# A change to a kernel

A Trainium2 kernel in raw Bass. Each change is traced through the code before it is run; then its result is given, and at the end why.

## The inputs

From the reference program:

~~~python
D_MODEL = 1024
BATCH = 1
SEQ = 256
DEPTH = 1
N_META = 16
CONV_DIM = 512
CONV_WIDTH = 31
N_HEADS = 8
QK_NOPE_DIM = 64
QK_ROPE_DIM = 32
QK_HEAD_DIM = QK_NOPE_DIM + QK_ROPE_DIM
V_HEAD_DIM = 64
Q_LORA_RANK = 256
KV_LORA_RANK = 128
ROPE_THETA = 10000.0
Q_BLOCK = 128
N_BRANCHES = 2
N_EXPERTS = 32
TOP_K = 4
D_FF = 1024
SWIGLU_LIMIT = 7.0
SWIGLU_ALPHA = 1.702
MOE_BLOCK = 256
NORM_EPS = 1e-6
NEG_INF = -1e30
COLS_CONV = 2 * CONV_DIM
COLS_Q = Q_LORA_RANK
COLS_KV = KV_LORA_RANK + QK_ROPE_DIM
COLS_GATE = N_BRANCHES * D_MODEL
IN_COLS = COLS_CONV + COLS_Q + COLS_KV + COLS_GATE
SPLITS = (COLS_CONV, COLS_CONV + COLS_Q, COLS_CONV + COLS_Q + COLS_KV)
kernel_name = 'hybrid_meta_conv_mla_moe_layer'
_drawn_inputs = setup_inputs
def setup_inputs(seed: int = 0) -> dict:
    key = jax.random.key(seed)
    ks = jax.random.split(key, 32)
    f32 = jnp.float32
    def w(k, shape, fan_in):
        return jax.random.normal(k, shape, f32) * (fan_in ** -0.5)
    def gain(k, shape):
        return 1.0 + 0.02 * jax.random.normal(k, shape, f32)
    def bias(k, shape, s=0.02):
        return s * jax.random.normal(k, shape, f32)
    Dp = DEPTH
    return {
        'x': jax.random.normal(ks[0], (BATCH, SEQ, D_MODEL), f32),
        'meta_tokens': jax.random.normal(ks[1], (N_META, D_MODEL), f32),
        'attn_norm_w': gain(ks[2], (Dp, D_MODEL)),
        'w_in': w(ks[3], (Dp, D_MODEL, IN_COLS), D_MODEL),
        'conv_dw_w': w(ks[4], (Dp, CONV_WIDTH, CONV_DIM), CONV_WIDTH),
        'conv_dw_b': bias(ks[5], (Dp, CONV_DIM)),
        'conv_ln_w': gain(ks[6], (Dp, CONV_DIM)),
        'conv_ln_b': bias(ks[7], (Dp, CONV_DIM)),
        'conv_pw2_w': w(ks[8], (Dp, CONV_DIM, D_MODEL), CONV_DIM),
        'q_a_norm_w': gain(ks[9], (Dp, Q_LORA_RANK)),
        'w_q_b': w(ks[10], (Dp, Q_LORA_RANK, N_HEADS * QK_HEAD_DIM), Q_LORA_RANK),
        'kv_a_norm_w': gain(ks[11], (Dp, KV_LORA_RANK)),
        'w_kv_b': w(ks[12], (Dp, KV_LORA_RANK, N_HEADS * (QK_NOPE_DIM + V_HEAD_DIM)), KV_LORA_RANK),
        'q_norm_w': gain(ks[13], (Dp, QK_HEAD_DIM)),
        'k_norm_w': gain(ks[14], (Dp, QK_HEAD_DIM)),
        'w_o_mla': w(ks[15], (Dp, N_HEADS * V_HEAD_DIM, D_MODEL), N_HEADS * V_HEAD_DIM),
        'gate_b': bias(ks[16], (Dp, COLS_GATE)),
        'w_out': w(ks[17], (Dp, D_MODEL, D_MODEL), D_MODEL),
        'ffn_norm_w': gain(ks[18], (Dp, D_MODEL)),
        'router_w': w(ks[19], (Dp, D_MODEL, N_EXPERTS), D_MODEL),
        'router_b': bias(ks[20], (Dp, N_EXPERTS), 0.01),
        'w_gate_up': w(ks[21], (Dp, N_EXPERTS, D_MODEL, 2 * D_FF), D_MODEL),
        'b_gate_up': bias(ks[22], (Dp, N_EXPERTS, 2 * D_FF)),
        'w_down': w(ks[23], (Dp, N_EXPERTS, D_FF, D_MODEL), D_FF),
        'b_down': bias(ks[24], (Dp, N_EXPERTS, D_MODEL)),
    }
def setup_inputs(seed=0):
    import zlib
    import numpy as np
    out = dict(_drawn_inputs(seed))
    spreads = {}
    factors = {'kv_a_norm_w': 3.008,
     'q_norm_w': 4.393,
     'k_norm_w': 3.296,
     'gate_b': 3.162,
     'b_gate_up': 5.309,
     'b_down': 6.093}
    for name, (base, spread) in spreads.items():
        noise = np.random.default_rng([zlib.crc32(name.encode()), seed]).standard_normal(out[name].shape)
        drawn = base * np.exp(spread * noise) if base else spread * noise
        out[name] = __import__('jax').numpy.asarray(drawn.astype(out[name].dtype))
    for name, factor in factors.items():
        out[name] = (out[name] * factor).astype(out[name].dtype)
    return out
~~~

## The kernel

This version passes the check below. Parts that the changes do not touch are left out, as marked.

~~~python
from contextlib import ExitStack
import numpy as np
import concourse.bass as bass
from concourse import mybir
F32 = mybir.dt.float32
BF16 = mybir.dt.bfloat16
I32 = mybir.dt.int32
U32 = mybir.dt.uint32
ALU = mybir.AluOpType
ACT = mybir.ActivationFunctionType
AX_X = mybir.AxisListType.X
P = 128
D = 1024
KD = D // P
SEQ = 256
# ... lines 16 to 18 left out
CT = CONV // P
TAPS = 31
PAD = TAPS - 1 - META
H = 8
NOPE, ROPE, VD = 64, 32, 64
# ... lines 24 to 29 left out
E = 32
TOPK = 4
FF = 1024
SLOTS = 64
EXTRA = SEQ * TOPK // SLOTS
GC, GR = 4, 2
DC, DR = 2, 4
PER, RING10 = GC + DC, 10
ROUND = 5
SIDE = [0, 1, 0, 1, 2]
# ... lines 40 to 43 left out
C_ID, C_ONE, C_TRI, C_MASK, C_IOTA, C_RK, C_RQ, C_SEL, C_END = 0, 128, 256, 384, 656, 913, 1009, 1073, 1105
R_ATTN, R_DWB, R_LNW, R_LNB, R_QA, R_KVA, R_GB, R_FFN, R_END = 0, 8, 12, 16, 20, 22, 23, 39, 47
def constants():
# ... lines 47 to 53 left out
    half = ROPE // 2
    inv = np.float32(10000.0) ** (-np.arange(half, dtype=np.float32) / np.float32(half))
    for col, first in [(C_RK, 0), (C_RK + 32, 128), (C_RK + 64, 256), (C_RQ, META), (C_RQ + 32, META + 128)]:
# ... lines 57 to 64 left out
def bank_plan():
    plan, turns = {}, [[] for _ in range(8)]
    def add(job, bank, release, value):
        plan[job] = (bank, len(turns[bank]), (release, value))
        turns[bank].append(job)
# ... lines 70 to 102 left out
        add(("ht",) + job, 7, "hT_ready" if i < 4 else "hT_last", i + 1 if i < 4 else 1)
    add(("lg", 0), 5, "logits_ready", 1)
    add(("rank", 0), 5, "rank_ready", 1)
# ... lines 106 to 124 stand in the diff
    with ctx:
        named = {}
        def sem(name):
            named[name] = ctx.enter_context(nc.semaphore(name))
            return named[name]
        GU, DN, W = 16384, 8192, 12248
        arena = ctx.enter_context(nc.sbuf_tensor("arena", [P, 2 * GU + DN + W], F32))
        psum = ctx.enter_context(nc.psum_tensor("psum", [P, 8, 512], F32))
        def words(at, n):
            return arena[:, at:at + n]
# ... lines 135 to 137 left out
        CHUNK = 4096
        slot_at = [A0 + CHUNK, A0 + 2 * CHUNK, A0, A0 + 3 * CHUNK, D0, D0 + CHUNK] + [B0 + CHUNK * c for c in range(4)]
        slot_gu = [grid(at, GR, 2 * FF) for at in slot_at]
        slot_dn = [grid(at, DR, D) for at in slot_at]
        RING = 6
        win = [grid(A0 + 2048 * s, KD, 256) for s in range(RING)]
        at = A0 + 2048 * RING
# ... lines 145 to 162 left out
        at = B0 + 8192
# ... lines 164 to 171 left out
        at = W0 + C_END
# ... lines 173 to 175 left out
        WB = at
# ... lines 177 to 181 left out
        tmp = words(at, 2304)
        prob = grid(at, 2, L); at += 2 * L
        sm = grid(at, 2, L); at += 2 * L
        probT = words(at, 4 * 5 * P).rearrange("p (b h k) -> p b h k", b=2, h=2); at += 4 * 5 * P
        assert at <= W0 + W
        idle = words(WB, SEQ)
        hT = grid(WB, KD, P)
# ... lines 189 to 195 stand in the diff
        ph_first = grid(at, 2, SLOTS); at += 2 * SLOTS
        tk = words(at, 512); at += 512
        def half_words(at):
# ... lines 199 to 212 stand in the diff
        g_s = words(at, 512); at += 512
        aT = grid(at, 4, P); at += 512
        a_s = words(at, 512); at += 512
# ... lines 216 to 221 stand in the diff
        def cols(i, n):
            return small[:, i:i + n]
        ssx, rsx, knc, qnc, knr, qnr, hs = cols(0, 3), cols(3, 3), cols(6, 1), cols(7, 1), cols(8, 32), cols(40, 32), \
# ... lines 225 to 232 left out
        rankp, gate, maskt = (cols(i, 64).rearrange("p (t e) -> p t e", t=2) for i in (128, 192, 256))
        ovf = cols(320, 16)
        ove, ovb = cols(336, 16).bitcast(I32), cols(352, 16).bitcast(I32)
        bank_full = [sem(f"bank_full{b}") for b in range(8)]
        dve_step, act_step, pool_step = sem("dve_step"), sem("act_step"), sem("pool_step")
        in_ident, in_const, in_attn, in_rows, in_cols = (sem(n) for n in ("in_ident", "in_const", "in_attn", "in_rows", "in_cols"))
        in_x = [sem(f"in_x{t}") for t in range(3)]
        in_win = [sem(f"in_win{s}") for s in range(RING)]
# ... lines 241 to 246 stand in the diff
                     "kraw_ready qraw_ready ksq_ready qsq_ready khvar_ready khroot_ready qhvar_ready qhroot_ready k_ready q_ready "
                     "kT_ready qT_ready max_ready exp_ready prob_ready probT_ready gT_ready gates_ready oT_ready conv_step "
# ... lines 249 to 255 stand in the diff
        S = type("Semaphores", (), named)
        block = ctx.enter_context(nc.Block())
        TR = [P, P, META]
        pieces = ["kv", "q"] + [("c", j) for j in range(CT)] + [("g", j) for j in range(8)]
        win_parts = {"kv": [(0, COL_KV, KVL + ROPE)], "q": [(0, COL_Q, QL)]}
        win_parts.update({("c", j): [(0, P * j, P), (P, CONV + P * j, P)] for j in range(CT)})
        win_parts.update({("g", j): [(0, COL_G + 256 * j, 256)] for j in range(8)})
        piece_at = {name: (i % RING, 16 * sum(len(win_parts[pieces[k]]) for k in range(i % RING, i + 1, RING)))
# ... lines 264 to 274 left out
        def _(sp):
            sp.dma_start(xpos[0:META, 2, :], x[2 * P - META:SEQ, :]).then_inc(in_x[2], 16)
            sp.dma_start(xpos[0:META, 0, :], a["meta_tokens"]).then_inc(in_x[0], 16)
            sp.dma_start(xpos[META:P, 0, :], x[0:P - META, :]).then_inc(in_x[0], 16)
            sp.dma_start(xpos[:, 1, :], x[P - META:2 * P - META, :]).then_inc(in_x[1], 16)
            def load_win(i):
                slot, name = i % RING, pieces[i]
                if i >= RING:
                    sp.wait_ge(*piece_used[pieces[i - RING]])
                src = w_in.rearrange("(k p) c -> p k c", p=P)
                for to, frm, n in win_parts[name]:
                    sp.dma_start(win[slot][:, :, to:to + n], src[:, :, frm:frm + n]).then_inc(in_win[slot], 16)
            for i in range(2):
                load_win(i)
            sp.dma_start(const[:, P:C_END], a["const"][:, P:C_END]).then_inc(in_const, 16)
            for i in range(2, 4):
                load_win(i)
            sp.dma_start(wkvb, a["w_kv_b"][0]).then_inc(in_wkvb, 16)
            sp.dma_start(wqb, a["w_q_b"][0].rearrange("(k p) c -> p k c", p=P)).then_inc(in_wqb, 16)
            for i in range(4, 10):
                load_win(i)
            sp.dma_start(wo, a["w_o_mla"][0].rearrange("(k p) c -> p k c", p=P)).then_inc(in_wo, 16)
            sp.dma_start(pw2, a["conv_pw2_w"][0].rearrange("(k p) c -> p k c", p=P)).then_inc(in_pw2, 16)
            for i in range(10, len(pieces)):
                load_win(i)
            def load(e, piece, slot):
                w = weights_gu if piece < GC else weights_dn
                src = w[e:e + 1] if isinstance(e, int) else w[bass.ds(e, 1)]
                if piece < GC:
                    src = src[:, piece * GR * P:(piece + 1) * GR * P, :]
                    if isinstance(e, int) and e == 0:
                        src = src.rearrange("a (j p) f -> p (a j) f", j=GR)
                    else:
                        src = src.rearrange("a (p j) f -> p (a j) f", j=GR)
                else:
                    h = piece - GC
                    src = src[:, h * DR * P:(h + 1) * DR * P, :].rearrange("a (p j) f -> p (a j) f", j=DR)
                to = slot_gu[slot] if piece < GC else slot_dn[slot]
                sp.dma_start(to, src).then_inc(in_slot[slot], 16)
            def load_last():
                src = weights_dn[E - 1, DR * P:2 * DR * P, :].rearrange("(p j) f -> p j f", j=DR)
                slot = (E * PER - 1) % RING10
                for j in range(DR):
                    sp.dma_start(slot_dn[slot][:, j, :], src[:, j, :]).then_inc(in_last[j], 16)
            def load_piece(k):
                load(*piece_number(k), k % RING10)
            sp.wait_ge(*piece_used["g", 3])
            load_piece(0)
            sp.wait_ge(*piece_used["g", 5])
            load_piece(1)
            sp.wait_ge(S.oT_ready, 4)
# ... lines 326 to 328 left out
            for t in range(2):
                sp.dma_start(h1[:, t, :], x[t * P:(t + 1) * P, :]).then_inc(in_res, 16)
            sp.dma_start(rwt, a["router_w"][0].rearrange("(k p) e -> p k e", p=P)).then_inc(in_router, 16)
            sp.dma_start(router_bias, a["router_b"][0].partition_broadcast(P)).then_inc(in_router, 16)
            for k in (2, 3):
                load_piece(k)
            sp.wait_ge(S.ymix_ready, 4)
            load_piece(4)
            sp.wait_ge(S.mix_ready, 4)
            for k in (5, 6, 7):
                load_piece(k)
# ... lines 340 to 354 stand in the diff
                with sp.Fori(0, count) as j:
# ... lines 356 to 364 stand in the diff
        @block.gpsimd
        def _(pool):
# ... lines 367 to 382 left out
            nc.gpsimd.memset(probT[:, :, :, 0:2 * P], 0.0).then_inc(S.zero_clear, 1)
            pool.wait_ge(S.oT_ready, 4)
# ... lines 385 to 395 stand in the diff
            def fill(job):
                bank, turn, _ = plan[job]
                if turn:
                    release, value = plan[turns[bank][turn - 1]][2]
                    pe.wait_ge(named[release], value)
                return psum[:, bank, :]
            def filled(job, ins):
                ins.then_inc(bank_full[plan[job][0]], 1)
# ... lines 404 to 424 left out
            def project(b, piece, c0, m, n0, n):
                slot, value = piece_at[piece]
                pe.wait_ge(in_win[slot], value)
# ... lines 428 to 504 left out
            def gate_tile(s, first, last):
                b = fill(("gate", s)) if first == 0 else psum[:, plan["gate", s][0], :]
                slot, value = piece_at["g", s // 2]
# ... lines 508 to 565 left out
            def total(t, c):
                return psum[:, 2 * t + c, :]
# ... lines 568 to 576 left out
            def turn_state(part):
                t, c, n = part
                pe.wait_ge(S.h1_ready, OUT_PARTS.index(part) + 1)
# ... lines 580 to 586 left out
            def router(t, first, last):
                if first == 0:
                    pe.wait_ge(S.router_ready, 1)
                    fill(("lg", t))
                for k in range(first, last):
                    ins = mm(small_bank[:, LG[t]:LG[t] + E], hT[:, k, :], rwt[:, k, :], start=(t == 0 and k == 0),
                             stop=(k == KD - 1), skip_group_check=True)
                if last == KD:
                    filled(("lg", t), ins)
            def residual(t, c):
                mm(total(t, c), ident, h1[:, t, c * 512:(c + 1) * 512], start=True, stop=False, skip_group_check=True)
            project_out(OUT_PARTS[0], 0, KD)
            project_out(OUT_PARTS[1], 0, KD)
            project_out(OUT_PARTS[2], 0, 2)
            turn_state(OUT_PARTS[0])
            project_out(OUT_PARTS[2], 2, 5)
            turn_state(OUT_PARTS[1])
            project_out(OUT_PARTS[2], 5, KD)
            pe.wait_ge(S.hT_ready, 2)
            router(0, 0, KD)
# ... lines 607 to 613 left out
            filled(("rank", 0), mm(small_bank[:, RANK + E:RANK + 2 * E], ones, maskt[:, 0, :], start=False, stop=False,
                                   skip_group_check=True))
# ... lines 616 to 619 left out
            project_out(OUT_PARTS[4], 4, KD)
            pe.wait_ge(S.hT_ready, 4)
            router(1, 4, 6)
            def gather_first(t):
                pe.wait_ge(S.place_ready, t + 1)
                for k in range(KD):
                    last = mm(psum[:, 6, k * SLOTS:(k + 1) * SLOTS], h1[:, t, k * P:(k + 1) * P],
# ... lines 627 to 632 stand in the diff
            pe.wait_ge(S.mask_ready, 2)
# ... lines 634 to 650 stand in the diff
                pe.wait_ge(S.split_ready, 2 * GC)
                pe.wait_ge(S.sT_ready, n)
                for k in range(KD):
                    for t in range(2):
                        for part in range(3):
                            last = mm(X[:, k * SLOTS:(k + 1) * SLOTS], xn3[:, t, part, k * P:(k + 1) * P],
                                      ph[i][:, t, :], start=(t == 0 and part == 0), stop=(t == 1 and part == 2))
                last.then_inc(S.gathered, 1)
            def turn(n, i):
                pe.wait_ge(S.xe_ready, n + 1)
                pe.wait_ge(S.built, n + 1)
# ... lines 662 to 706 stand in the diff
                        pe.wait_ge(in_slot[slot], loads)
                    for j in range(DR):
                        if h and in_pieces:
# ... lines 710 to 716 stand in the diff
                pe.wait_ge(S.y_ready, n + 1)
                for t in range(2):
                    for c in range(2):
                        last = mm(total(t, c), sT[i][64 * c:64 * c + 64, t, :], y_s[64 * c:64 * c + 64, :],
                                  start=False, stop=False, skip_group_check=True)
                    last.then_inc(S.scattered if t else S.scattered0, 1)
            def landed(k, more=0):
                return k % RING10, 16 * (k // RING10 + 1) + more
            def gu_of(n, more=0):
                return [landed(gate_up_piece(n, c), more) for c in range(GC)]
            def dn_of(n, more=0):
# ... lines 728 to 762 stand in the diff
            with pe.If(count > 0):
                with pe.Fori(0, count) as j:
# ... lines 765 to 774 stand in the diff
            f = nc.scalar.activation
            def full(job):
                bank, turn, _ = plan[job]
                act.wait_ge(bank_full[bank], turn + 1)
                return psum[:, bank, :]
# ... lines 780 to 785 left out
            act.dma_start(ident, a["const"][:, C_ID:C_ID + P]).then_inc(in_ident, 16)
# ... lines 787 to 795 left out
            for i, t in enumerate((2, 0, 1)):
# ... lines 797 to 800 left out
                f(rsx[:, t:t + 1], ssx[:, t:t + 1], ACT.Sqrt, scale=1.0 / D, bias=eps).then_inc(S.xroot_ready, 1)
# ... lines 802 to 811 left out
            nc.scalar.copy(kpeT, full("kpe")[:, 0:L]).then_inc(S.kpe_ready, 1)
            b = full("par")
            nc.scalar.copy(par[:, R_DWB:R_END], b[:, R_DWB:R_END])
            nc.scalar.copy(dw, b[:, 128:128 + TAPS * CT]).then_inc(S.par_ready, 1)
# ... lines 816 to 818 left out
            def conv_gate(j):
                if j >= 2:
                    act.wait_ge(S.convin_ready, j - 1)
                f(sig[:, j % 2, :], full(("cg", j))[:, 0:L], ACT.Sigmoid).then_inc(S.csig_ready, 1)
# ... lines 823 to 829 left out
            for t in range(3):
                for c in range(2):
# ... lines 832 to 835 left out
                    nc.scalar.copy(v_heads, b[:, :, NOPE:NOPE + VD]).then_inc(S.v_ready, 1)
# ... lines 837 to 900 left out
            def square_sum(part):
                t, c, n = OUT_PARTS[part]
                act.wait_ge(S.h1_ready, part + 1)
                f(squares[:, 0:n], h1[:, t, c:c + n], ACT.Square, accum_out=ssq[:, part:part + 1]).then_inc(S.ssq_ready, 1)
            def turned_in(part):
                t, c, n = OUT_PARTS[part]
                b = full(("ht",) + OUT_PARTS[part])[:, 0:n]
                nc.scalar.copy(hT[:, c // P:(c + n) // P, :], b.rearrange("p (k n) -> p k n", n=P)).then_inc(S.hT_ready, 1)
            def root(t, part):
                act.wait_ge(S.ssq_ready, part + 1)
# ... lines 911 to 927 left out
            for t in range(2):
                act.wait_ge(S.bound_ready, t + 1)
                y = tk[:, E * t:E * (t + 1)]
                f(y, y, ACT.Exp, bias=tk[:, 124 + t:125 + t]).then_inc(S.exp_done, 1)
            def high_part(m):
                t, c = m // GC, m % GC
                f(xn3[:, t, 0, 256 * c:256 * (c + 1)].rearrange("p (j q) -> p j q", j=GR),
                  h1[:, t, 256 * c:256 * (c + 1)].rearrange("p (q j) -> p j q", j=GR), ACT.Copy, scale=rsh[:, t:t + 1]
                  ).then_inc(S.hi_ready, 1)
            def middle_part(m):
                t, c = m // GC, m % GC
                act.wait_ge(S.remains_ready, m + 1)
                nc.scalar.copy(xn3[:, t, 1, 256 * c:256 * (c + 1)], remains[:, m % 2, :]).then_inc(S.mid_ready, 1)
# ... lines 941 to 947 left out
            X, Y = psum[:, 6, :], psum[:, 7, :]
            def turned_out(n, i):
                act.wait_ge(S.turned, n + 1)
                nc.scalar.copy(sT[i], X[:, 0:2 * P].rearrange("p (t s) -> p t s", t=2)).then_inc(S.sT_ready, 1)
            def sigmoid(n):
                act.wait_ge(S.g_ready, n + 1)
                f(sg, g_s, ACT.Sigmoid, scale=ALPHA).then_inc(S.sg_ready, 1)
            def act_out(n):
                act.wait_ge(S.aT_done, n + 1)
                nc.scalar.copy(aT, Y.rearrange("p (c s) -> p c s", c=4)).then_inc(S.aT_ready, 1)
            def result_out(n, last_act=None):
# ... lines 959 to 980 stand in the diff
            act.wait_ge(S.overflow_ready, 1)
            count = act.value_load(ovni[0:1, :], min_val=0, max_val=EXTRA)
            with act.If(count > 0):
                with act.Fori(0, count) as j:
                    n = j + E
                    turned_out(n, 0)
                    sigmoid(n)
                    act_out(n)
                    act.wait_ge(S.used, PER * n + PER)
                    result_out(n)
# ... lines 991 to 996 stand in the diff
            tt, ts, stt = nc.vector.tensor_tensor, nc.vector.tensor_scalar, nc.vector.scalar_tensor_tensor
            def link(ins):
# ... lines 999 to 1001 left out
            def full(job):
                bank, turn, _ = plan[job]
                dve.wait_ge(bank_full[bank], turn + 1)
                return psum[:, bank, :]
            def scaled(i, t):
# ... lines 1007 to 1009 left out
                for c in range(parts):
                    part = xpos[0:r, t, c * D // parts:(c + 1) * D // parts]
                    ts(part, part, rsx[0:r, t:t + 1], None, ALU.mult).then_inc(S.xs_ready, 1)
            def turned_in(job):
# ... lines 1014 to 1017 left out
                tt(hnT[:, 4 * c:4 * c + n, t * P:t * P + r], b, w, ALU.mult).then_inc(S.hn_ready, 1)
            scaled(0, 2)
            nc.vector.tensor_copy(par[:, R_ATTN:R_ATTN + KD], full("pa")[:, 0:KD]).then_inc(S.pa_ready, 1)
# ... lines 1021 to 1027 left out
            def conv_in(j):
                b = full(("ca", j))
                dve.wait_ge(S.csig_ready, j + 1)
                tt(hc[:, j, PAD:], b[:, 0:L], sig[:, j % 2, :], ALU.mult).then_inc(S.convin_ready, 1)
# ... lines 1032 to 1048 left out
            ts(rsb, full("ssk")[:, 0:L], 1.0 / KVL, EPS, ALU.mult, ALU.add).then_inc(S.lvar_ready, 1)
            ts(rsb2, full("ssq")[:, 0:SEQ], 1.0 / QL, EPS, ALU.mult, ALU.add).then_inc(S.lvar_ready, 1)
# ... lines 1051 to 1063 left out
            def rotary(y, tiles, nr, rope, sq_ready):
                n, half = tiles * H, ROPE // 2
# ... lines 1066 to 1074 left out
                part = [tmp[:, (2 + i) * n * half:(3 + i) * n * half].rearrange("p (t h d) -> p t h d", t=tiles, h=H)
# ... lines 1076 to 1107 left out
            for s in range(2 * H):
                h, t = s // 2, s % 2
                b = full(("s", s))
                first = C_MASK + (P if t == 0 else 0)
# ... lines 1112 to 1141 left out
            tt(acc, acc, rsb2.unsqueeze(1).to_broadcast([P, CT, SEQ]), ALU.mult).then_inc(S.lny_ready, 1)
            attention_mix(2)
            attention_mix(3)
            dve.wait_ge(S.ymix_ready, 4)
# ... lines 1146 to 1162 left out
            def out_part(i):
                t, c, n = OUT_PARTS[i]
                y = h1[:, t, c:c + n]
                tt(y, full(("ho",) + OUT_PARTS[i])[:, 0:n], y, ALU.add).then_inc(S.h1_ready, 1)
            def rest_of(to, part, add):
                dve.wait_ge(S.ssq_ready, part + 1)
# ... lines 1169 to 1189 left out
            def gates(t):
# ... lines 1191 to 1194 left out
                ts(gate[:, t, :], gate[:, t, :], inv4[:, t:t + 1], None, ALU.mult).then_inc(S.gate_ready, 1)
            def columns(base):
                return iota[:, 1:1 + SLOTS] if isinstance(base, int) else iota[:, bass.ds(base, SLOTS)]
            def build_rows(e, i, t, base):
                col = slice(e, e + 1) if isinstance(e, int) else bass.ds(e, 1)
                return ts(ph[i][:, t, :], columns(base), rankp[:, t, col], None, ALU.is_equal)
# ... lines 1201 to 1239 stand in the diff
            out_part(1)
            out_part(2)
            link(rest_of(1, 2, EPS))
# ... lines 1243 to 1245 left out
            first = SIDE[-1]
# ... lines 1247 to 1250 left out
            nc.vector.tensor_copy(hT[:, 6:8, :], full(("ht",) + OUT_PARTS[4])[:, 0:2 * P].rearrange("p (k n) -> p k n", k=2)
                                  ).then_inc(S.hT_last, 1)
            scores_of(1)
            bounds(1)
# ... lines 1255 to 1269 stand in the diff
                if m >= 2:
                    dve.wait_ge(S.split_ready, m - 1)
                stt(remains[:, m % 2, :].rearrange("p (j q) -> p j q", j=GR),
                    h1[:, t, 256 * c:256 * (c + 1)].rearrange("p (q j) -> p j q", j=GR), rsh[:, t:t + 1],
                    xn3[:, t, 0, 256 * c:256 * (c + 1)].rearrange("p (j q) -> p j q", j=GR), ALU.mult, ALU.subtract
                    ).then_inc(S.remains_ready, 1)
            def low_part(m):
                t, c = m // GC, m % GC
                dve.wait_ge(S.mid_ready, m + 1)
                tt(xn3[:, t, 2, 256 * c:256 * (c + 1)], remains[:, m % 2, :], xn3[:, t, 1, 256 * c:256 * (c + 1)],
                   ALU.subtract).then_inc(S.split_ready, 1)
# ... lines 1281 to 1288 left out
            dve.wait_ge(S.cnt_ready, 1)
# ... lines 1290 to 1300 left out
            link(tt(turns1, turns1, turns2, ALU.add))
            link(ts(turns2, turns1, float(SLOTS), float(SLOTS + 1), ALU.mult, ALU.add))
            link(stt(ovf, turns1, -32.0, ovf, ALU.mult, ALU.add))
            nc.vector.tensor_copy(ove, ovf)
            nc.vector.tensor_copy(ovb, turns2)
            nc.vector.tensor_copy(ovni, ovn).then_inc(S.overflow_ready, 1)
# ... lines 1307 to 1329 stand in the diff
def kernel(**inputs):
    import concourse.bacc as bacc
    from concourse.bass_utils import run_bass_kernel_spmd
# ... lines 1333 to 1341 left out
~~~

## The check

Each version is built for the chip and then run in the instruction-level simulator with its race detector on. The run must end, and the outputs must be finite and agree with the reference within bounds. A version can fail by a data race, a semaphore race, a deadlock, NaN or inf, wrong values, a read of memory that it has not written, or a refusal by the build. The simulator fills memory that was never written with NaN and refuses most reads of bytes that still belong to an earlier tile.

## Change 1, to the kernel above

~~~diff
--- before.py
+++ after.py
@@ -106,19 +106,21 @@
     add(("lg", 1), 5, "logits_ready", 2)
     add(("rank", 1), 5, "rank_ready", 2)
     add("cnt", 7, "cnt_ready", 1)
-    add("gt", 7, "gateT_ready", 1)
     return plan, turns
 def gate_up_piece(n, c):
+    if n == E - 1:
+        return PER * n + c
     return PER * n - 2 + c if n else c
 def down_piece(n, h):
-    return PER * n + 8 + h if n < E - 1 else PER * E - 2 + h
+    if n >= E - 2:
+        return PER * n + 4 + h
+    return PER * n + 8 + h
+ORDER = {gate_up_piece(n, c): (n, c) for n in range(E) for c in range(GC)}
+ORDER.update({down_piece(n, h): (n, GC + h) for n in range(E) for h in range(DC)})
 def piece_number(k):
-    if k < GC:
-        return 0, k
-    if k >= PER * E - 2:
-        return E - 1, GC + k - (PER * E - 2)
-    n, off = (k + 2) // PER, (k + 2) % PER
-    return (n, off) if off < GC else (n - 1, off)
+    return ORDER[k]
+def piece_use(n, h):
+    return down_piece(n, h) + 1
 def layer(nc, a, out):
     plan, turns = bank_plan()
     ctx = ExitStack()
@@ -189,7 +191,7 @@
         mixT = grid(WB + 1024, KD, SEQ)
         h1 = grid(WB + 3072, 2, D)
         at = WB + 5248
-        bdown = words(at, D); at += D
+        at += D
         biasgu = words(at, FF); at += FF
         ov_s = words(at, 320)
         rwt = grid(at, KD, E); at += KD * E
@@ -199,14 +201,14 @@
             return words(at, 64).bitcast(BF16).rearrange("p (t s) -> p t s", t=2)
         wp = [grid(at, 2, P), grid(WB + 5248, 2, P), grid(at + 256, 2, P)]; at += 512
         ph = [half_words(at), half_words(WB + 5120), half_words(at + 64)]; at += 128
-        pick = [words(at, 64), words(WB + 5184, 64), words(at + 64, 64)]; at += 128
+        pick = [words(at, 64), words(WB + 5184, 64), rwt[:, 0:2, :].rearrange("p k e -> p (k e)"),
+                rwt[:, 2:4, :].rearrange("p k e -> p (k e)"), words(at + 64, 64)]; at += 128
         xe = [grid(at, KD, SLOTS), grid(WB + 5504, KD, SLOTS), grid(at + 512, KD, SLOTS)]; at += 1024
         sT = [grid(at, 2, P), grid(WB + 6016, 2, P), grid(at + 256, 2, P)]; at += 512
         fnw = words(at, KD); at += KD
         assert at <= W0 + W
         squares = xe[0].rearrange("p k s -> p (k s)")
         router_bias = tk[:, 384:384 + E]
-        gateT = tk[:, 128:384]
         xn3 = words(WB, 3072).bitcast(BF16).rearrange("p (t s d) -> p t s d", t=2, s=3)
         remains = xe[0].rearrange("p k s -> p (k s)").rearrange("p (b n) -> p b n", b=2)
         at = WB + 3072
@@ -216,6 +218,7 @@
         y_s = words(at, 512); at += 512
         sg = y_s
         ysb = grid(slot_at[2], 4, 512)
+        x_end = words(slot_at[3], 768)
         ident, ones = const[:, C_ID:C_ID + P], const[:, C_ONE:C_ONE + P]
         tri, iota = const[:, C_TRI:C_TRI + P], const[:, C_IOTA:C_IOTA + 257]
         sel = const[:, C_SEL:C_SEL + E]
@@ -241,6 +244,7 @@
         in_wqb, in_wkvb, in_wo, in_pw2 = sem("in_wqb"), sem("in_wkvb"), sem("in_wo"), sem("in_pw2")
         in_wout, in_res, in_router, in_bias = sem("in_wout"), sem("in_res"), sem("in_router"), sem("in_bias")
         in_slot = [sem(f"in_slot{i}") for i in range(RING10)]
+        in_end = sem("in_end")
         in_last = [sem(f"in_last{j}") for j in range(DR)]
         for name in ("cols_clear pads_clear zero_clear pa_ready par_ready hn_act xss_ready xroot_ready xs_ready hn_ready "
                      "squares kpe_ready lvar_ready lroot_ready lat_ready csig_ready convin_ready v_ready "
@@ -249,7 +253,7 @@
                      "lnsum_ready lncent_ready lnsq_ready lnvar_ready lnroot_ready lny_ready silu_ready ymix_ready mix_ready "
                      "h1_ready ssq_ready rest_ready h1root_ready hT_ready hT_last "
                      "router_ready logits_ready bound_ready exp_done mask_ready rank_ready place_ready "
-                     "hi_ready remains_ready mid_ready split_ready cnt_ready gate_ready gateT_ready overflow_ready used built gathered "
+                     "hi_ready remains_ready mid_ready split_ready cnt_ready gate_ready overflow_ready used built gathered "
                      "xe_half xe_ready turned sT_ready g_ready a_step sg_ready act_ready aT_done aT_ready y_ready scattered0 scattered "
                      "fin_act fin_dve stored").split():
             sem(name)
@@ -340,15 +344,20 @@
             for k in (8, 9):
                 sp.wait_ge(S.h1_ready, 3 if k == 8 else 5)
                 load_piece(k)
-            with sp.Fori(0, (E - 2) // ROUND) as it:
+            rounds = (E - 2) // ROUND - 1
+            with sp.Fori(0, rounds) as it:
                 for k in range(RING10, RING10 + ROUND * PER):
                     e, piece = piece_number(k)
                     sp.wait_ge(S.used, ROUND * PER * it + (k - RING10 + 1))
                     load(ROUND * it + e, piece, k % RING10)
-            sp.wait_ge(S.used, PER * E - 2 - RING10 + 1)
-            load_piece(PER * E - 2)
-            sp.wait_ge(S.used, PER * E - 1 - RING10 + 1)
-            load_last()
+            for k in range(RING10 + ROUND * PER * rounds, PER * E):
+                sp.wait_ge(S.used, k - RING10 + 1)
+                if k < PER * E - 1:
+                    load_piece(k)
+                else:
+                    load_last()
+            sp.wait_ge(S.used, piece_use(E - 3, DC - 1))
+            sp.dma_start(x_end, x[P:2 * P, 0:768]).then_inc(in_end, 16)
             sp.wait_ge(S.overflow_ready, 1)
             count = sp.value_load(ovni[0:1, :], min_val=0, max_val=EXTRA)
             with sp.If(count > 0):
@@ -356,9 +365,11 @@
                     e = sp.value_load(ove[0:1, bass.ds(j, 1)], min_val=0, max_val=E - 1)
                     sp.wait_ge(S.used, PER * j + PER * E)
                     for piece in range(PER):
-                        load(e, piece, piece)
+                        load(e, piece, GC + piece)
             for i in range(4):
                 sp.wait_ge(S.fin_act if i < 2 else S.fin_dve, i % 2 + 1)
+                if i == 3:
+                    sp.wait_ge(S.fin_act, 3)
                 sp.dma_start(out[0, (i // 2) * P:(i // 2 + 1) * P, (i % 2) * 512:(i % 2 + 1) * 512], ysb[:, i, :]
                              ).then_inc(S.stored, 16)
             sp.wait_ge(S.stored, 64)
@@ -385,11 +396,11 @@
             for o in range(2):
                 pool.dma_start(biasgu[E * o:E * (o + 1), :], a["b_gate_up"][0][:, FF * o:FF * (o + 1)]
                                ).then_inc(in_bias, 16)
+                pool.dma_start(biasgu[E * (2 + o):E * (3 + o), 0:512], a["b_down"][0][:, 512 * o:512 * (o + 1)]
+                               ).then_inc(in_bias, 16)
             with nc.allow_non_contiguous_dma(reason="the norm's weight in the order of the experts' rows"):
                 pool.dma_start(fnw.rearrange("p (c j) -> p c j", j=GR),
                                a["ffn_norm_w"][0].rearrange("(c p j) -> p c j", c=GC, j=GR)).then_inc(in_bias, 16)
-            pool.wait_ge(S.ymix_ready, 4)
-            pool.dma_start(bdown[0:E, :], a["b_down"][0]).then_inc(in_bias, 16)
         @block.tensor
         def _(pe):
             mm = nc.tensor.matmul
@@ -627,6 +638,7 @@
                               ph_first[:, t, :], start=(t == 0 and k == 0), stop=(t == 1), skip_group_check=True)
                 return last
             turn_state(OUT_PARTS[4])
+            mm(total(1, 1)[:, 256:512], ident, h1[:, 1, 768:D], start=False, stop=False, skip_group_check=True)
             pe.wait_ge(S.hT_last, 1)
             router(1, 6, KD)
             gather_first(0)
@@ -634,17 +646,15 @@
             fill(("rank", 1))
             filled(("rank", 1), mm(small_bank[:, RANK + E:RANK + 2 * E], tri, maskt[:, 1, :], start=False, stop=True,
                                    skip_group_check=True))
+            b = fill("cnt")[:, 0:E]
+            mm(b, ones, maskt[:, 0, :], start=True, stop=False)
+            filled("cnt", mm(b, ones, maskt[:, 1, :], start=False, stop=True))
+            residual(0, 0)
             gather_first(1).then_inc(S.gathered, 1)
+            residual(0, 1)
             def free(bank):
                 release, value = plan[turns[bank][-1]][2]
                 pe.wait_ge(named[release], value)
-            def down_biases():
-                pe.wait_ge(S.gateT_ready, 1)
-                pe.wait_ge(in_bias, 64)
-                for t in range(2):
-                    for c in range(2):
-                        mm(total(t, c), gateT[0:E, t * P:(t + 1) * P], bdown[0:E, c * 512:(c + 1) * 512],
-                           start=False, stop=False, skip_group_check=True)
             G, U, X, Y = (psum[:, bank, :] for bank in range(4, 8))
             def gather(n, i):
                 pe.wait_ge(S.built, n + 1)
@@ -662,45 +672,42 @@
                 for t in range(2):
                     last = nc.tensor.transpose(X[:, t * P:(t + 1) * P], wp[i][:, t, :], ident)
                 last.then_inc(S.turned, 1)
-            def biases(i, first):
+            def biases(n, p, first):
+                if first:
+                    pe.wait_ge(S.built, n + 1)
+                    pe.wait_ge(S.g_ready, n)
+                    pe.wait_ge(S.a_step, 2 * n - 1)
                 for half in range(2):
                     for o, b in ((0, G), (1, U)):
-                        last = mm(b[64 * half:64 * half + 64, :], pick[i][E * o:E * (o + 1), :],
+                        last = mm(b[64 * half:64 * half + 64, :], pick[p][E * o:E * (o + 1), :],
                                   biasgu[E * o:E * (o + 1), half * 512:half * 512 + 512], start=first, stop=not first)
                 return last
-            def gate_up(n, i, pieces, bias_last=False):
-                if not bias_last:
-                    biases(i, True)
-                    pe.wait_ge(S.xe_ready, n + 1)
+            def gate_up_part(i, c, piece, first=False, last_stops=True):
+                slot, loads = piece
+                pe.wait_ge(in_slot[slot], loads)
+                for j in range(GR):
+                    k = GR * c + j
+                    for o, b in ((0, G), (FF, U)):
+                        for half in range(2):
+                            last = mm(b[64 * half:64 * half + 64, :], xe[i][:, k, :],
+                                      slot_gu[slot][:, j, o + half * 512:o + half * 512 + 512],
+                                      start=(k == 0 and first), stop=(k == KD - 1 and last_stops))
+                return last
+            def gate_up(n, i, pieces):
+                pe.wait_ge(S.xe_ready, n + 1)
                 for c in range(GC):
-                    if bias_last:
-                        pe.wait_ge(*((S.xe_half, 1) if c == 0 else (S.xe_ready, 1)))
-                    if bias_last and c == GC - 1:
-                        for t in range(2):
-                            for part in range(2):
-                                residual(t, part)
-                    slot, loads = pieces[c]
-                    pe.wait_ge(in_slot[slot], loads)
-                    for j in range(GR):
-                        k = GR * c + j
-                        for o, b in ((0, G), (FF, U)):
-                            for half in range(2):
-                                last = mm(b[64 * half:64 * half + 64, :], xe[i][:, k, :],
-                                          slot_gu[slot][:, j, o + half * 512:o + half * 512 + 512],
-                                          start=(k == 0 and bias_last), stop=(k == KD - 1 and not bias_last))
-                    if c == GC - 1 and bias_last:
-                        pe.wait_ge(S.built, 1)
-                        pe.wait_ge(in_bias, 64)
-                        last = biases(i, False)
-                    last.then_inc(S.used, 1)
+                    gate_up_part(i, c, pieces[c]).then_inc(S.used, 1)
             def turn_act(n):
                 pe.wait_ge(S.act_ready, n + 1)
                 cols_of = a_s.rearrange("p (q j) -> p j q", j=DR)
                 for j in range(DR):
                     last = nc.tensor.transpose(Y[:, j * P:(j + 1) * P], cols_of[:, j, :], ident)
                 last.then_inc(S.aT_done, 1)
-            def down(n, pieces, in_pieces=False):
+            def down(n, p, pieces, in_pieces=False):
                 pe.wait_ge(S.aT_ready, n + 1)
+                for c in range(2):
+                    rows_of = slice(E * (2 + c), E * (3 + c))
+                    mm(Y[64 * c:64 * c + 64, :], pick[p][rows_of, :], biasgu[rows_of, 0:512], start=True, stop=False)
                 for h in range(DC):
                     slot, loads = pieces[h]
                     if h == 0 or not in_pieces:
@@ -710,7 +717,7 @@
                             pe.wait_ge(in_last[j], 16)
                         for c in range(2):
                             last = mm(Y[64 * c:64 * c + 64, :], aT[:, j, 64 * h:64 * h + 64],
-                                      slot_dn[slot][:, j, c * 512:(c + 1) * 512], start=(h == 0 and j == 0),
+                                      slot_dn[slot][:, j, c * 512:(c + 1) * 512], start=False,
                                       stop=(h == DC - 1 and j == DR - 1))
                     last.then_inc(S.used, 1)
             def scatter(n, i):
@@ -728,35 +735,41 @@
                 return [landed(down_piece(n, h), more) for h in range(DC)]
             free(4)
             free(5)
-            gate_up(0, SIDE[-1], gu_of(0), bias_last=True)
-            b = fill("cnt")[:, 0:E]
-            mm(b, ones, maskt[:, 0, :], start=True, stop=False)
-            filled("cnt", mm(b, ones, maskt[:, 1, :], start=False, stop=True))
-            turn(0, SIDE[-1])
-            pe.wait_ge(S.gate_ready, 2)
-            b = fill("gt")
-            for t in range(2):
-                last = nc.tensor.transpose(b[0:E, t * P:(t + 1) * P], gate[:, t, :], ident)
-            filled("gt", last)
-            down_biases()
+            first = SIDE[-1]
+            for c in range(GC):
+                pe.wait_ge(*((S.xe_half, 1) if c == 0 else (S.xe_ready, 1)))
+                if c == GC - 1:
+                    turn(0, first)
+                last = gate_up_part(first, c, gu_of(0)[c], first=True, last_stops=False)
+                if c == GC - 1:
+                    pe.wait_ge(S.built, 1)
+                    pe.wait_ge(in_bias, 80)
+                    last = biases(0, ROUND - 1, False)
+                last.then_inc(S.used, 1)
             gather(1, SIDE[0])
-            turn(1, SIDE[0])
-            turn_act(0)
+            biases(1, 0, True)
             with pe.Fori(0, (E - 2) // ROUND) as it:
                 more = 16 * (ROUND * PER // RING10) * it
                 for u in range(ROUND):
                     n, after = ROUND * it + (1 + u), SIDE[(u + 1) % ROUND]
                     gate_up(n, SIDE[u], gu_of(1 + u, more))
+                    turn(n, SIDE[u])
+                    turn_act(n - 1)
                     gather(n + 1, after)
-                    down(n - 1, dn_of(u, more))
+                    down(n - 1, (u - 1) % ROUND, dn_of(u, more))
+                    biases(n + 1, (u + 1) % ROUND, True)
                     scatter(n - 1, SIDE[u - 1])
-                    turn(n + 1, after)
-                    turn_act(n)
-            gate_up(E - 1, SIDE[0], gu_of(E - 1))
-            down(E - 2, dn_of(E - 2))
-            scatter(E - 2, SIDE[-1])
+            turn_act(E - 2)
+            down(E - 2, ROUND - 1, dn_of(E - 2))
+            pe.wait_ge(S.xe_ready, E)
+            for c in range(GC):
+                gate_up_part(SIDE[0], c, gu_of(E - 1)[c]).then_inc(S.used, 1)
+                if c == 0:
+                    scatter(E - 2, SIDE[-1])
+                if c == 1:
+                    turn(E - 1, SIDE[0])
             turn_act(E - 1)
-            down(E - 1, dn_of(E - 1), in_pieces=True)
+            down(E - 1, 0, dn_of(E - 1), in_pieces=True)
             scatter(E - 1, SIDE[0])
             pe.wait_ge(S.overflow_ready, 1)
             count = pe.value_load(ovni[0:1, :], min_val=0, max_val=EXTRA)
@@ -765,10 +778,11 @@
                     n = j + E
                     gather(n, 0)
                     turn(n, 0)
-                    pieces = [(k, 16 * ((PER * E - 2 - k) // RING10 + 2) + 16 * j) for k in range(PER)]
+                    pieces = [(GC + k, 16 * ((PER * E - 1) // RING10 + 1) + 16 * j) for k in range(PER)]
+                    biases(n, 0, True)
                     gate_up(n, 0, pieces[0:GC])
                     turn_act(n)
-                    down(n, pieces[GC:PER])
+                    down(n, 0, pieces[GC:PER])
                     scatter(n, 0)
         @block.scalar
         def _(act):
@@ -959,22 +973,21 @@
                 if last_act is not None:
                     act.wait_ge(S.act_ready, last_act + 1)
                 nc.scalar.copy(y_s, Y).then_inc(S.y_ready, 1)
+            turned_out(0, SIDE[-1])
             sigmoid(0)
-            turned_out(0, SIDE[-1])
-            nc.scalar.copy(gateT[0:E, :], full("gt")[0:E, 0:SEQ]).then_inc(S.gateT_ready, 1)
-            turned_out(1, SIDE[0])
-            act_out(0)
             with act.Fori(0, (E - 2) // ROUND) as it:
                 for u in range(ROUND):
                     n = ROUND * it + (1 + u)
+                    turned_out(n, SIDE[u])
                     sigmoid(n)
+                    act_out(n - 1)
                     act.wait_ge(S.used, PER * n + 4)
                     result_out(n - 1, n)
-                    turned_out(n + 1, SIDE[(u + 1) % ROUND])
-                    act_out(n)
+            act_out(E - 2)
+            act.wait_ge(S.used, PER * (E - 1))
+            result_out(E - 2, E - 2)
+            turned_out(E - 1, SIDE[0])
             sigmoid(E - 1)
-            act.wait_ge(S.used, PER * (E - 1) + 4)
-            result_out(E - 2, E - 1)
             act_out(E - 1)
             act.wait_ge(S.used, PER * E)
             result_out(E - 1)
@@ -991,6 +1004,8 @@
             act.wait_ge(S.scattered0, count + E)
             for i in range(2):
                 nc.scalar.copy(ysb[:, i, :], psum[:, i, :]).then_inc(S.fin_act, 1)
+            act.wait_ge(S.scattered, count + E)
+            nc.scalar.copy(ysb[:, 3, 256:512], psum[:, 3, 256:512]).then_inc(S.fin_act, 1)
         @block.vector
         def _(dve):
             chain = [0]
@@ -1201,39 +1216,42 @@
             def build_first(t):
                 ts(ph_first[:, t, :], columns(0), rankp[:, t, 0:1], rsh[:, t:t + 1], ALU.is_equal, ALU.mult
                    ).then_inc(S.place_ready, 1)
-            def build_rest(e, i, base):
+            def build_rest(e, i, p, base):
                 col = slice(e, e + 1) if isinstance(e, int) else bass.ds(e, 1)
                 for t in range(2):
                     ts(wp[i][:, t, :].rearrange("p (c s) -> p c s", c=2),
                        columns(base).unsqueeze(1).to_broadcast([P, 2, SLOTS]), rankp[:, t, col], gate[:, t, col],
                        ALU.is_equal, ALU.mult)
-                nc.vector.tensor_copy(pick[i][0:2 * E, :], sel[0:2 * E, col].to_broadcast([2 * E, SLOTS])
-                                      ).then_inc(S.built, 1)
-            def build(e, i, base):
+                nc.vector.tensor_copy(pick[p], sel[:, col].to_broadcast([P, SLOTS])).then_inc(S.built, 1)
+            def build(e, i, p, base):
                 for t in range(2):
                     build_rows(e, i, t, base)
-                build_rest(e, i, base)
+                build_rest(e, i, p, base)
             G, U, X = psum[:, 4, :], psum[:, 5, :], psum[:, 6, :]
             def rows_out(i, first, last, fnw=fnw):
                 n = last - first
                 return tt(xe[i][:, first:last, :], X[:, first * SLOTS:last * SLOTS].rearrange("p (k s) -> p k s", k=n),
                           fnw[:, first:last].unsqueeze(2).to_broadcast([P, n, SLOTS]), ALU.mult)
             counts = ov_s[:, 0:E]
+            def rows_of(n, i):
+                dve.wait_ge(S.gathered, n + 1)
+                rows_out(i, 0, KD).then_inc(S.xe_ready, 1)
             def activations(n, used, after=None, first=False):
                 dve.wait_ge(S.used, used)
                 ts(g_s, G, LIMIT, None, ALU.min).then_inc(S.g_ready, 1)
+                if not first:
+                    dve.wait_ge(S.aT_done, n)
                 ts(a_s, U, LIMIT, -LIMIT, ALU.min, ALU.max).then_inc(S.a_step, 1)
                 if first:
-                    nc.vector.tensor_copy(counts, full("cnt")[:, 0:E]).then_inc(S.cnt_ready, 1)
+                    rows_of(1, after)
                 dve.wait_ge(S.g_ready, n + 1)
                 dve.wait_ge(S.a_step, 2 * n + 1)
                 stt(a_s, a_s, 1.0, g_s, ALU.add, ALU.mult).then_inc(S.a_step, 1)
                 dve.wait_ge(S.a_step, 2 * n + 2)
                 dve.wait_ge(S.sg_ready, n + 1)
                 tt(a_s, a_s, sg, ALU.mult).then_inc(S.act_ready, 1)
-                if after is not None:
-                    dve.wait_ge(S.gathered, n + 2)
-                    rows_out(after, 0, KD).then_inc(S.xe_ready, 1)
+                if after is not None and not first:
+                    rows_of(n + 1, after)
             dve.wait_ge(in_res, 32)
             out_part(0)
             rest_of(0, 0, EPS).then_inc(S.rest_ready, 1)
@@ -1255,15 +1273,16 @@
             placed(1)
             build_first(1)
             gates(0)
-            dve.wait_ge(in_bias, 64)
+            dve.wait_ge(in_bias, 80)
             dve.wait_ge(S.gathered, 1)
             natural = par[:, R_FFN:R_FFN + KD]
             rows_out(first, 0, GR, natural).then_inc(S.xe_half, 1)
             rows_out(first, GR, KD, natural).then_inc(S.xe_ready, 1)
             gates(1)
             dve.wait_ge(S.gate_ready, 2)
-            build_rest(0, first, 0)
-            build(1, SIDE[0], 0)
+            build_rest(0, first, ROUND - 1, 0)
+            build(1, SIDE[0], 0, 0)
+            nc.vector.tensor_copy(counts, full("cnt")[:, 0:E]).then_inc(S.cnt_ready, 1)
             def remains_of(m):
                 t, c = m // GC, m % GC
                 dve.wait_ge(S.hi_ready, m + 1)
@@ -1307,23 +1326,24 @@
             with dve.Fori(0, (E - 2) // ROUND) as it:
                 for u in range(ROUND):
                     after = SIDE[(u + 1) % ROUND]
-                    build(ROUND * it + (2 + u), after, 0)
+                    build(ROUND * it + (2 + u), after, (u + 1) % ROUND, 0)
                     n = ROUND * it + (1 + u)
                     activations(n, PER * n + 2, after)
-            activations(E - 1, PER * (E - 1) + 2)
+            activations(E - 1, PER * (E - 1) + 4)
             dve.wait_ge(S.overflow_ready, 1)
             count = dve.value_load(ovni[0:1, :], min_val=0, max_val=EXTRA)
             with dve.If(count > 0):
                 with dve.Fori(0, count) as j:
                     e = dve.value_load(ove[0:1, bass.ds(j, 1)], min_val=0, max_val=E - 1)
                     base = dve.value_load(ovb[0:1, bass.ds(j, 1)], min_val=0, max_val=256 - SLOTS + 1)
-                    build(e, 0, base)
+                    build(e, 0, 0, base)
                     dve.wait_ge(S.gathered, j + E + 1)
                     rows_out(0, 0, KD).then_inc(S.xe_ready, 1)
                     activations(j + E, PER * j + PER * E + GC)
             dve.wait_ge(S.scattered, count + E)
-            for i in range(2):
-                nc.vector.tensor_copy(ysb[:, 2 + i, :], psum[:, 2 + i, :]).then_inc(S.fin_dve, 1)
+            dve.wait_ge(in_end, 16)
+            tt(ysb[:, 2, :], psum[:, 2, :], x_end[:, 0:512], ALU.add).then_inc(S.fin_dve, 1)
+            tt(ysb[:, 3, 0:256], psum[:, 3, 0:256], x_end[:, 512:768], ALU.add).then_inc(S.fin_dve, 1)
 _INS = ["x", "meta_tokens", "attn_norm_w", "w_in", "conv_dw_w", "conv_dw_b", "conv_ln_w", "conv_ln_b", "conv_pw2_w",
         "q_a_norm_w", "w_q_b", "kv_a_norm_w", "w_kv_b", "q_norm_w", "k_norm_w", "w_o_mla", "gate_b", "w_out",
         "ffn_norm_w", "router_w", "router_b", "w_gate_up", "b_gate_up", "w_down", "b_down"]
~~~

### Trace

1. Hunks in order:
   - `bank_plan`: job "gt" leaves bank 7.
   - Piece order: experts 30 and 31 are renumbered, `ORDER` is a table, `piece_use` is new.
   - `bdown` goes, its words stay reserved. `pick` has five buffers, two inside `rwt`. `gateT` goes.
   - `x_end` takes 768 words of slot 3. `in_end` is new, `gateT_ready` goes.
   - SP: 5 rounds, then static loads, the `x_end` load, overflow into slots 4..9, and a third `fin_act`.
   - Pool: `b_down` goes into `biasgu` rows 64..127; `in_bias` totals 80.
   - PE: bank 3 columns 256:512 get h1. Residuals cover t=0 only. "cnt" is earlier, biases are prefetched, the down bias goes into Y, and loop and tail are reordered.
   - ACT and DVE: matching reorder, and a split end of bank 3.

2. Is `ORDER` a permutation of 0..191?
   - Gate pieces: expert 0 has 0..3, n=1..30 have 6n-2..6n+1 (last 178..181), and 31 has 186..189.
   - Down pieces: n<30 have 6n+8 and 6n+9 (8,9 up to 182,183), 30 has 184,185, and 31 has 190,191.
   - Every number occurs once. PE consumes gate 0, gate 1, down 0, ..., gate 30, down 29, down 30, gate 31, down 31, so `used` passes 4, 8, 10, ..., 182, 184, 186, 190, 192. The orders match.

3. SP loads. `rounds` is 30//5-1 = 5, so 10..159 load in the loop (30 per trip, a multiple of 10 slots), and 160..191 statically behind `used >= k-9`. Piece 191 uses `in_last`, which `down(E - 1, ..., in_pieces=True)` waits for at h=1. Slot 3 last holds piece 183, and `piece_use(E - 3, DC - 1)` is 184, so `x_end` is written after that read.

4. Overflow slot counts. Slots 4..9 receive 19 loads each (4..184, 9..189). The wait is 16*(191//10+1)+16j = 320+16j, the 20th load at j=0. `ysb` in slot 2 and `x_end` in slot 3 are clear of these slots.

5. `in_bias`: four bias loads and `fnw` make 5*16 = 80, and both waits say 80. The down-bias operands both start at partition 64 or 96, K=32, and the output is 64 partitions by 512 fp32, one bank. Each half starts its own quadrants with `start=True`, and later products use `start=False`. `wp` carries the gate, so scatter weights the bias correctly. Whether `sel` is filled in rows 64..127 stands in lines left out.

6. `pick[2]` and `pick[3]` lie on `rwt`, and `counts = ov_s[:, 0:E]` shares the first words. The router's reads precede "cnt" on PE, and `counts` is copied after `full("cnt")`. The overflow arithmetic precedes the Fori on DVE, and experts 3 and 4 are built inside it. Where `ovni` lives is left out.

7. Can PE overwrite G/U too early? `biases(n+1)` waits `g_ready >= n+1` and `a_step >= 2n+1`, the two reads of expert n. For n=0 this gives 1 and 1, and DVE makes both before `rows_of(1, after)` waits for `gathered` 2. PE's `gather(1)` needs `sT_ready` 1, which `turned_out(0, SIDE[-1])` now gives first. No cycle there.

8. Middle trip n=7: `gate_up` brings `used` to 44, DVE waits 44. `turn(7)`, then `turn_act(6)` needs `act_ready` 7, from the trip before. DVE's `aT_done >= 7` guards `a_s`. `sigmoid(7)` overwrites `sg`, which is `y_s`. Its `g_ready` 8 follows `used` 44, behind `scatter(5)` on PE. `result_out(6, 7)` waits `act_ready` 8.

9. Tail: `turn_act(30)`, `down(30)` brings 186, ACT copies Y, and `scatter(30)` comes after c=0. DVE's wait of 6*31+4 = 190 puts `g_ready` 32, and so the sigmoid's write of `y_s`, behind `scatter(30)`. `turned_out(31)` precedes it, and `turn` at c=1 feeds it. No deadlock.

10. Residual. Bank 2 and bank 3 columns 0:256 get x only at the end, so they must still hold the `ho` results. That is right if parts 2 and 3 lie in banks 2 and 3, whose plan is left out. Overwriting columns 256:512 with `start=False` is right where the last `start=True` there cleared the bank's bits and no matmul has written those columns since. `g_s` lies on h1, but DVE waits for `used` after every PE read of h1.

11. `pick` reuse in the loop: expert n+1 is built into slot n%5, last used by expert n-4, whose down has long finished before DVE's earlier `used` wait. In overflow, `build(e, 0, 0, base)` writes `pick[0]`, and expert 31 also has p=0. Which wait holds it? DVE last waited `used` 190, then `sg_ready` 32. `down(E - 1, 0, ...)` reads `pick[0]` only after `aT_ready` 32, bringing 191 and 192. Nothing orders that read before the new write. The same occurs between overflow trips. In the old code `pick` was read only before `used`. This is a real race whenever count > 0; the printed lines do not give count, and an average of 32 tokens against 64 slots may make it 0.

12. The end, run on every input. ACT: `act.wait_ge(S.scattered, count + E)`, then `nc.scalar.copy(ysb[:, 3, 256:512], psum[:, 3, 256:512])`. DVE: the same wait plus `in_end`, then bank 2, then `tt(ysb[:, 3, 0:256], psum[:, 3, 0:256], ...)`. Does a wait separate them? Neither waits on `fin_act` or `fin_dve`; only SP does. The columns are disjoint, but the bank and all four quadrants are the same. The Trainium skill's PSUM page says a ScalarE read with a VectorE read of one bank and quadrant collides even on disjoint columns.

13. Timing of step 12: ACT has two 512-column copies after `scattered0`, DVE one 512-column add after `scattered`, so both arrive at bank 3 at about the same time. The old code gave ACT banks 0 and 1 and DVE banks 2 and 3. SP's wait for `fin_act` 3 covers only the store.

14. Weighing. The order, counts, slots and main pipeline hold. Two unordered pairs remain: the bank 3 reads at the end, present on every run, and `pick[0]` in overflow, present only if an expert overflows. Both are of the same class. Doubt remains whether two reads of one bank are reported, and whether count is zero. The forecast is a data race, the bank 3 conflict being the one every input reaches.

Verdict before the run: it fails with a data race (chance of passing: 46 in 100).

### Result

The version failed with a data race.

~~~text
PsumBankConflict: PSUM bank conflict (core 0): DVE READ(psum) and the earlier Activation READ(psum) both use PSUM bank 3, partitions 0-31, and nothing orders them: the earlier instruction is Activation instruction #300 and engine DVE is only synchronized with Activation instructions through #297.
Prior Instruction I-2903 : ACT TensorCopy wait:S[scattered]>=R[Activation_tmp_2896] out=[dt.float32@arena_set+1792:[[53208, 128], [1, 256]]] in=[dt.float32@psum_set+1792:[[4096, 128], [1, 256]]]  update:S[fin_act]++1
Current Instruction I-4066 : DVE TensorTensor out=[dt.float32@arena_set+1536:[[53208, 128], [1, 256]]] in=[dt.float32@psum_set+1536:[[4096, 128], [1, 256]], dt.float32@arena_set+12800:[[53208, 128], [1, 256]]] op=AluOpType.add  update:S[fin_dve]++1
Prior Instruction Traceback:
  File 
~~~

## Trying a fix

Step 12 found it: the ACT TensorCopy I-2903 reads bank 3 from +1792, the DVE TensorTensor I-4066 from +1536, and DVE is synchronized only through #297, not #300. ACT must wait for `fin_dve` 2. Step 11's unguarded `pick[0]` needs a `used` wait on DVE.

~~~diff
--- before.py
+++ after.py
@@ -1006,4 +1006,5 @@
                 nc.scalar.copy(ysb[:, i, :], psum[:, i, :]).then_inc(S.fin_act, 1)
             act.wait_ge(S.scattered, count + E)
+            act.wait_ge(S.fin_dve, 2)
             nc.scalar.copy(ysb[:, 3, 256:512], psum[:, 3, 256:512]).then_inc(S.fin_act, 1)
         @block.vector
@@ -1337,4 +1338,5 @@
                     e = dve.value_load(ove[0:1, bass.ds(j, 1)], min_val=0, max_val=E - 1)
                     base = dve.value_load(ovb[0:1, bass.ds(j, 1)], min_val=0, max_val=256 - SLOTS + 1)
+                    dve.wait_ge(S.used, PER * j + PER * E)
                     build(e, 0, 0, base)
                     dve.wait_ge(S.gathered, j + E + 1)
~~~

DVE's second `fin_dve` increment follows its bank 3 read, so ACT's copy is now ordered behind it, and DVE waits for nothing of ACT after that. In overflow, `used` reaches 192 + 6j without the build of trip j, so the new wait closes no cycle. What remains is a fault behind the first, mainly wrong values in banks 2 and 3, since the bank plan is left out. A pass is likely. Chance of passing: 86 in 100.

The patched version passed the check.

The run confirms that the `fin_dve` wait orders the two bank 3 reads; the patched version was not run on a chip. It cures the fault and gives up the overlap of those reads; because it waits for `fin_dve` 2, it also holds ACT's copy behind DVE's `in_end` wait and its bank 2 add. ACT's preceding `scattered` wait is now redundant. The `used` wait in overflow closes step 11's race by the code, but also holds back the `ph` and `wp` builds, and no run shows that `count` exceeded 0, so it is not proven.

## Why change 1 failed

The Trainium skill's PSUM page gives the rule: two engines may not access one bank and quadrant at once, reads against reads and disjoint columns included. Before the change ACT drained banks 0 and 1 and DVE banks 2 and 3, so no order was needed.

On a chip, the page reports `PSUM_COLLISION` and mostly wrong data for colliding readers when the reads overlap. Whether they overlap here was not run.

The trace in hindsight. The forecast was right, and step 12 decided it. The result settles the doubt in step 14 whether read against read is reported. Step 13's close arrival is an estimate; the message shows only missing order. Step 10 and `sel` in step 5 rested on left-out lines; the patched version's pass bears them out on the check's inputs.

Step 11's `pick[0]` race stands in the failing version's printed lines whenever `count` > 0. The old code read `pick` only before the `used` increments on which DVE waited; moving the down bias into `down` put a read behind them. The patched version adds the missing wait. Whether the test's inputs overflow is not shown.

To carry over. When a change lets two of TensorE, ScalarE and VectorE access one PSUM bank in the same quadrant, look for a wait from one engine's access to the other's, even if the columns are disjoint or both only read. A shared wait on the producer gives no such order.
